# A change to a kernel

A Trainium2 kernel in raw Bass. Each change is traced through the code before it is run; then its result is given, and at the end why.

## The inputs

From the reference program:

~~~python
D_MODEL = 1024
BATCH = 1
SEQ = 256
DEPTH = 2
CHUNK = 64
Q_BLOCK = 128
NORM_EPS = 1e-6
RWKV_HEADS = 8
RWKV_HEAD_DIM = 64
RWKV_WIDTH = RWKV_HEADS * RWKV_HEAD_DIM
DECAY_LORA = 64
ICLR_LORA = 64
GATE_LORA = 128
DECAY_SCALE = math.exp(-0.5)
LNX_EPS = 64e-5
MLA_HEADS = 8
Q_LORA = 384
KV_LORA = 256
QK_NOPE = 64
QK_ROPE = 32
V_HEAD = 64
ROPE_THETA = 10000.0
D_FF = 2816
N_EXPERTS = 8
TOP_K = 2
D_FF_EXPERT = 3584
N_DENSE = (DEPTH + 1) // 2
N_MOE = DEPTH // 2
SHIFT_SIZES = (RWKV_WIDTH, RWKV_WIDTH, RWKV_WIDTH, DECAY_LORA, ICLR_LORA, GATE_LORA)
REST_SIZES = (Q_LORA, KV_LORA, QK_ROPE, D_MODEL, D_MODEL)
SHIFT_WIDTH = sum(SHIFT_SIZES)
IN_WIDTH = SHIFT_WIDTH + sum(REST_SIZES)
HEAD_DIM = 64
A_HEADS = 8
IDX_HEADS = 4
IDX_DIM = 64
TOPK_MAX = 256
B_HEADS = 4
B_VDIM = 2 * HEAD_DIM
D_A = A_HEADS * HEAD_DIM
D_B = B_HEADS * B_VDIM
FFN_HIDDEN = -(-8 * D_MODEL // (3 * 256)) * 256
EPS = 1e-6
DENSE_Q_BLOCK = 128
SPARSE_Q_BLOCK = 32
POS_OFFSET_MAX = 4096
def setup_inputs(seed=0):
    out = dict(first_inputs(seed))
    for name, value in second_inputs(seed + 1).items():
        if name != "x":
            out[name + "_2"] = value
    return out
def setup_inputs(seed=0):
    import zlib
    import numpy as np
    out = dict(_drawn_inputs(seed))
    spreads = {}
    factors = {'a0': 3.275,
     'k_k': 4.222,
     'lnx_g': 3.534,
     'lnx_b': 4.752,
     'q_norm': 7.506,
     'kv_norm': 3.501,
     'router_b': 3.096,
     'a_q_norm_2': 8.0,
     'a_k_norm_2': 8.0,
     'idx_k_norm_2': 3.684,
     'b_q_norm_2': 4.416,
     'b_k_norm_2': 4.991,
     'b_subln_2': 3.488}
    for name, (base, spread) in spreads.items():
        noise = np.random.default_rng([zlib.crc32(name.encode()), seed]).standard_normal(out[name].shape)
        drawn = base * np.exp(spread * noise) if base else spread * noise
        out[name] = __import__('jax').numpy.asarray(drawn.astype(out[name].dtype))
    for name, factor in factors.items():
        out[name] = (out[name] * factor).astype(out[name].dtype)
    return out
~~~

## The kernel

This version passes the check below. Parts that the changes do not touch are left out, as marked.

~~~python
import math
from contextlib import ExitStack
import numpy as np
import concourse.bass as bass
import concourse.mybir as mybir
F32 = mybir.dt.float32
I32 = mybir.dt.int32
ALU = mybir.AluOpType
ACT = mybir.ActivationFunctionType
AX = mybir.AxisListType
P = 128
T = 256
TT = T // P
D = 1024
KD = D // P
# ... lines 16 to 26 left out
EXPERTS = 8
FW = 256
SLOTS = 6
NB = 4
MLA_SCALE = 96 ** -0.5
HEAD_SCALE = 64 ** -0.5
# ... lines 33 to 47 stand in the diff
ROUND = 1.5 * 2 ** 23
CONST = {}
# ... lines 50 to 56 stand in the diff
V1 = {}
_at = 0
for _n, _w in [("ada_b0", 24), ("ada_b1", 24), ("norm_mix", 8), ("norm_ffn", 8), ("tshift_mu", 14), ("w0", 4),
# ... lines 60 to 84 left out
def constants():
    k = np.zeros((P, NCONST), np.float32)
    def put(name, a, rows=slice(0, P)):
        at, w = CONST[name]
        k[rows, at:at + w] = a
# ... lines 90 to 114 left out
    f32, f64 = np.float32(10000) ** (-np.arange(0, 32, 2, dtype=np.float32) / np.float32(32)), \
        np.float32(1) / np.float32(10000) ** (np.arange(0, 64, 2, dtype=np.float32) / np.float32(64))
    f[64:96, 0] = np.tile(f32, 2)
    f[:, 1] = np.tile(f64, 4)
    put("freq", f)
    put("eps", np.array([EPS, LNX_EPS, 1e-12], np.float32)[None, :])
# ... lines 121 to 127 stand in the diff
    def __init__(self, n):
        self.n, self.pos, self.done, self.per = n, 0, [0] * n, 0
    def next(self):
        b = self.pos % self.n
        self.pos += 1
# ... lines 133 to 136 left out
        self.pos = -(-self.pos // self.n) * self.n
        self.before, self.per = list(self.done), per
# ... lines 139 to 142 left out
def build(nc, A, out):
    ctx = ExitStack()
    with ctx:
        def sb(name, shape, dt=F32):
            return ctx.enter_context(nc.sbuf_tensor(name, shape, dt))
# ... lines 148 to 158 left out
        qa = sb("qa", [P, 6, T])
        sg = sb("sg", [P, 16, T])
        state = sb("state", [P, RJ, 64])
        xrhs = sb("xrhs", [P, 512])
        mod = sb("mod", [P, 24])
        mod_next = sb("mod_next", [P, 24])
        gain = sb("gain", [P, 8])
        cpad = sb("cpad", [P, KD, 43])
        small = sb("small", [P, 128])
        pc = sb("pc", [P, RJ, NCH])
# ... lines 169 to 175 stand in the diff
        ring_loaded = [sem(f"ring_loaded{i}") for i in range(SLOTS)]
        ring_used = [sem(f"ring_used{i}") for i in range(SLOTS)]
        filled = [sem(f"filled{i}") for i in range(NB + 4)]
        drained = [sem(f"drained{i}") for i in range(NB + 4)]
        dve_step, act_step = sem("dve_step"), sem("act_step")
        silu_ready = sem("silu_ready")
        acc_full = sem("acc_full")
        angles = sem("angles")
        selected, ids_ready, grouped, weighted = sem("selected"), sem("ids_ready"), sem("grouped"), sem("weighted")
        cw_copied = sem("cw_copied")
        y_full, y_drained = sem("y_full"), sem("y_drained")
# ... lines 187 to 225 left out
        sent, heard, used_banks = {}, {}, {}
        def one(name):
            sent[name] = sent.get(name, 0) + 1
            return 1
# ... lines 230 to 236 left out
            def read_out(key):
                b, k, per = used_banks[key]
                return drained[b], count(k + 1, per)
            def full(key):
                b, k, per = used_banks[key]
                return filled[b], count(k + 1, per)
            def stepped():
                steps[0] += 1
                return steps[0]
            return reg, count, next_of, read_out, full, stepped
        def psum_of(key):
            return area[used_banks[key][0]]
        def reader_of(key):
            return drained[used_banks[key][0]]
# ... lines 251 to 257 left out
        def c(name, lo=0, hi=None):
            a, w = CONST[name]
            return con[:, a + lo:a + (w if hi is None else hi)]
        def over(ap, n):
            return ap.unsqueeze(1).to_broadcast([ap.shape[0], n, ap.shape[-1]])
        ident, blk = c("ident"), c("blk")
# ... lines 264 to 305 left out
        sil = tiles(1, 4)
        hgT = W4[:, 0:KD * NJ * P].rearrange("p (k s) -> p k s", k=KD)
        y_at = KD * NJ * P
# ... lines 309 to 329 stand in the diff
        rl = W4[:, 12 * 1024:12 * 1024 + 1536].rearrange("p (h n) -> p h n", h=4)
        sc, wk, gt, eq = (W4[:, 14 * 1024 + i * 384:14 * 1024 + (i + 1) * 384] for i in range(4))
        selm = W4[:, 14 * 1024 + 1536:14 * 1024 + 1920]
# ... lines 333 to 335 left out
        oA2, oB2 = tiles(18, 4), tiles(19, 4)
        mrg2, tmp2 = tiles(12, 8), tiles(14, 4)
# ... lines 338 to 345 stand in the diff
            if tag[0] == "A":
                return sm2, pb2, pT2, oA2, selm, HEAD_SCALE, 8, 1
# ... lines 348 to 350 left out
        def _(pe):
            reg, count, next_of, read_out, full, stepped = counts_of("pe")
            banks, beside, slots = Turns(NB), ([3], [0] * 4), Turns(SLOTS)
            release = []
            def mm(o, lhsT, rhs, start=True, stop=True, last=False, skip=False):
                ins = nc.tensor.matmul(o, lhsT, rhs, start=start, stop=stop, skip_group_check=skip)
                if release and not last:
                    ins.then_inc(ring_used[release.pop(0)], 1)
                return ins
            def take(key):
                b, k, per = used_banks[key] = banks.next()
                if k or per:
                    pe.wait_ge(drained[b], count(k, per))
                return bank[b], filled[b]
            def take_beside(key, among=range(4)):
                at, used = beside
# ... lines 367 to 375 left out
            def piece(kc, n=None):
                s, k, per = slots.next()
                n = n or 2048 // kc
                pe.wait_ge(ring_loaded[s], count(k + 1, per) * 16)
                return s, (lambda k0, lo, hi: ring[:, s, k0 * n + lo:k0 * n + hi])
# ... lines 381 to 384 left out
            def sumsq(tag, groups, src=sq, take=take):
                pe.wait_ge(squared, next_of("squared"))
                for g, js in enumerate(groups):
                    t, f = take(tag + (g,))
                    contract(t[:, 0:T], len(js), lambda k: ones[:, :], lambda k: src[:, js[k], :]).then_inc(f, 1)
# ... lines 390 to 409 left out
            def attention(tag, q_of, k_of, v_of, rows, take_scores):
# ... lines 411 to 418 left out
                for hd in range(n):
# ... lines 420 to 431 left out
                    mm(t[rows(hd), P:T], v_of(hd, 1), pT[:, hd % 2, T:T + P], False, True, last=True,
                       skip=True).then_inc(f, 1)
            def norm_sums(tag, take=take):
                place = []
                def pair(p):
# ... lines 437 to 448 left out
            def project(tag, kt, src, pair=None):
                n = 2048 // kt
                for q in range(D // n):
                    s, w = piece(kt)
                    for m in range(n // P):
                        at = q * (n // P) + m
# ... lines 455 to 496 left out
            def ffn(key, pair):
                n = FF // FW
                for i in range(n):
                    ffn_up(key + (i,), i == 0)
                    for b in range(0 if i else 4):
                        mm(accum[:, 2 * b:2 * b + 2, :].rearrange("p m t -> p (m t)"), zeros, con[:, 0:512],
                           True, False, skip=True)
# ... lines 504 to 571 stand in the diff
                for a in range(TT):
                    for g in range(2):
                        t, f = take(("hnat", a, g))
                        for i in range(4):
                            ins = nc.tensor.transpose(t[:, i * P:(i + 1) * P], h[:, g * 4 + i, a * P:(a + 1) * P], ident)
# ... lines 577 to 583 left out
                mm(t[:, 16:24], ones[:, :], router["sel"](1), False, True, last=True).then_inc(f, 1)
                pe.wait_ge(*read_out(("hnat", 1, 1)))
                pe.wait_ge(grouped, next_of("grouped"))
                for lo, hi in GATHER:
                    for k in range(KD):
                        t, f = take(("gather", lo, k))
# ... lines 590 to 596 stand in the diff
                            ins = mm(t[:, n * T + a * P:n * T + (a + 1) * P],
                                     router[name](a)[:, r:r + 1].to_broadcast([P, P]), ident, last=True)
                    ins.then_inc(f, 1)
# ... lines 600 to 618 stand in the diff
                        ins.then_inc(acc_full, one("acc_full"))
                    if m in (3, 5, 7):
# ... lines 621 to 625 left out
            nc.tensor.transpose(t[:, 0:KD], c_rows, ident[0:KD, 0:KD]).then_inc(f, 1)
# ... lines 627 to 639 left out
            first = norm_sums(("n1", 0))
# ... lines 641 to 646 left out
            for v in range(3):
                t, f = take(("vec", v))
                nc.tensor.transpose(t[:, 0:P], vrow[:, v, :], ident).then_inc(f, 1)
            mod_columns(0, 0)
            for l in range(2):
                rest_at, mods_at, held = [0], [0], [None]
                def rest_tile():
# ... lines 654 to 659 left out
                    lo, M, at = tile
# ... lines 661 to 871 left out
            first = norm_sums(("m1", 0))
# ... lines 873 to 984 left out
        def _(act):
            reg, count, next_of, read_out, full, stepped = counts_of("act")
            def fn(o, i, f, **kw):
                return nc.scalar.activation(o, i, f, **kw)
# ... lines 989 to 992 left out
            def root(keys, buf, n, eps=0):
                at = 0
# ... lines 995 to 1064 left out
            for l in range(2):
# ... lines 1066 to 1179 left out
                fn(ysq[:, :, :], yT[:, :, :], ACT.Square).then_inc(squared, one("squared"))
# ... lines 1181 to 1203 left out
                else:
# ... lines 1205 to 1208 left out
                    for a in range(TT):
                        for g in range(2):
                            act.wait_ge(*full(("hnat", a, g)))
                            fn(h_nat[:, a, g * 512:(g + 1) * 512], psum_of(("hnat", a, g))[:, 0:512], ACT.Copy
                               ).then_inc(reader_of(("hnat", a, g)), 1)
                    for lo, hi in GATHER:
                        for k in range(0, KD, 2):
# ... lines 1216 to 1233 stand in the diff
            nc.scalar.activation(small[:, 4:8], psum_of(("lam",))[:, 0:4], ACT.Exp
                                 ).then_inc(reader_of(("lam",)), 1)
            x_squares()
            for l in range(2):
                root([(("m1", l, 0), 1)], rs, D)
                def head_squares(i):
                    g, n = HN_GROUPS[i]
                    fn(sq2[:, 0:n, :], qk[:, g:g + n, :], ACT.Square).then_inc(squared, one("squared"))
# ... lines 1242 to 1336 left out
        def _(dve):
            reg, count, next_of, read_out, full, stepped = counts_of("dve")
            gates = Turns(1)
            V = nc.vector
            def tt(o, a, b, op):
                return V.tensor_tensor(o, a, b, op)
            def ts(o, a, s1, s2=None, op0=ALU.mult, op1=ALU.add):
                return V.tensor_scalar(o, a, s1, s2, op0, op1) if s2 is not None else V.tensor_scalar(o, a, s1, None, op0)
            def stt(o, a, s, b, op0, op1):
                return V.scalar_tensor_tensor(out=o, in0=a, scalar=s, in1=b, op0=op0, op1=op1)
            MUL, ADD, SUB = ALU.mult, ALU.add, ALU.subtract
# ... lines 1348 to 1373 left out
            def attention(tag, lam=None):
# ... lines 1375 to 1385 left out
                def normed(u):
# ... lines 1387 to 1392 left out
                    if comps == 2 and u % 2:
# ... lines 1394 to 1397 left out
                        stt(p0[:, P:3 * P], p[:, P:3 * P], r[:, 1:2], p0[:, P:3 * P], MUL, ADD).then_inc(probs, one("probs"))
# ... lines 1399 to 1411 left out
            def pick(s, m, k, gt_, eq_, cum_, st):
                ts(gt_, s, m, op0=ALU.is_gt).then_inc(dve_step, 1)
                dve.wait_ge(dve_step, stepped())
                ts(eq_, s, m, op0=ALU.is_equal).then_inc(dve_step, 1)
                dve.wait_ge(dve_step, stepped())
                V.tensor_reduce(small[:, st:st + 1], gt_, AX.X, ADD).then_inc(dve_step, 1)
                dve.wait_ge(dve_step, stepped())
                ts(small[:, st:st + 1], small[:, st:st + 1], -1.0, float(k)).then_inc(dve_step, 1)
                dve.wait_ge(dve_step, stepped())
                n = s.shape[-1]
                V.tensor_tensor_scan(cum_, c("reset")[:, 1:2].to_broadcast([P, n]), eq_, 0.0, MUL, ADD).then_inc(dve_step, 1)
                dve.wait_ge(dve_step, stepped())
                ts(cum_, cum_, small[:, st:st + 1], op0=ALU.is_le).then_inc(dve_step, 1)
# ... lines 1425 to 1429 left out
            def gated_hidden(key, n):
                for i in range(n):
                    for m in range(2):
# ... lines 1433 to 1435 left out
                        _, k, per = gates.next()
                        dve.wait_ge(silu_ready, count(k + 1, per))
# ... lines 1438 to 1454 stand in the diff
                dve.wait_ge(selected, sent["selected"])
                dve.wait_ge(*full(("pos",)))
# ... lines 1457 to 1477 stand in the diff
                            ins = ts(pick_in[:, a, j * P + lo:j * P + hi], c("iota", at, at + hi - lo),
                                     router["posr"](a)[:, r:r + 1], op0=ALU.is_equal)
                ins.then_inc(grouped, one("grouped"))
                dve.wait_ge(router_exp, next_of("router_exp"))
                for a in range(TT):
                    tt(router["e"](a), router["e"](a), router["sel"](a), MUL).then_inc(dve_step, 1)
                    dve.wait_ge(dve_step, stepped())
                    V.tensor_reduce(small[:, 29:30], router["e"](a), AX.X, ADD).then_inc(dve_step, 1)
                    dve.wait_ge(dve_step, stepped())
                    V.reciprocal(small[:, 29:30], small[:, 29:30]).then_inc(dve_step, 1)
# ... lines 1488 to 1506 stand in the diff
            V.memset(ones[:, :], 1.0)
            V.memset(cpad[:, :, :], 0.0).then_inc(cpad_zeroed, one("cpad_zeroed"))
            V.memset(vrow[:, :, :], 0.0).then_inc(vectors_zeroed, one("vectors_zeroed"))
            def rotary_angles():
                dve.wait_ge(consts_in, next_of("consts_in", 16))
                dve.wait_ge(pos_in, next_of("pos_in", 32))
                V.tensor_copy(pos_f[:, 0:2, :], pos_i[:, :, :]).then_inc(dve_step, 1)
                dve.wait_ge(dve_step, stepped())
                for b in range(2):
                    for k, (add_turn, add_angle) in enumerate(((0.25, math.pi / 2), (0.0, 0.0))):
                        o = turn[:, 2 * b + k, :]
                        n_ = turns[:, 0, :]
                        ts(o, pos_f[:, b, :], c("freq")[:, b:b + 1]).then_inc(dve_step, 1)
                        dve.wait_ge(dve_step, stepped())
                        ts(n_, o, 1.0 / TWO_PI, add_turn).then_inc(dve_step, 1)
                        dve.wait_ge(dve_step, stepped())
                        ts(n_, n_, ROUND, op0=ADD).then_inc(dve_step, 1)
                        dve.wait_ge(dve_step, stepped())
                        ts(n_, n_, -ROUND, op0=ADD).then_inc(dve_step, 1)
                        dve.wait_ge(dve_step, stepped())
                        stt(o, n_, -TWO_PI_HI, o, MUL, ADD).then_inc(dve_step, 1)
                        dve.wait_ge(dve_step, stepped())
                        stt(o, n_, -(TWO_PI - TWO_PI_HI), o, MUL, ADD).then_inc(dve_step, 1)
                        dve.wait_ge(dve_step, stepped())
                        ts(o, o, add_angle, op0=ADD).then_inc(dve_step, 1)
                        dve.wait_ge(dve_step, stepped())
                        ts(o, o, 3.1415925, -3.1415925, ALU.min, ALU.max).then_inc(dve_step, 1)
                        dve.wait_ge(dve_step, stepped())
                ts(small[:, 126:127], turn[:, 0, 0:1], 1.0).then_inc(angles, one("angles"))
            for k in range(0, KD, 2):
                dve.wait_ge(*full(("xT", k)))
                t = psum_of(("xT", k))
                V.tensor_copy(x[:, k:k + 2, :], t[:, 0:512].rearrange("p (j t) -> p j t", t=T)).then_inc(reader_of(("xT", k)), 1)
            dve.wait_ge(*read_out(("xT", 6)))
            for l in range(2):
                if l == 0:
                    rotary_angles()
                    for v in range(3):
                        dve.wait_ge(*full(("vec", v)))
                        t = psum_of(("vec", v))
                        V.tensor_copy(pv[:, v, :], t[:, 0:P]).then_inc(reader_of(("vec", v)), 1)
# ... lines 1548 to 1716 left out
                tt(kpe[pe_rows, 1, :], qa[pe_rows, 5, :], rope[pe_rows, 0, :], MUL).then_inc(dve_step, 1)
# ... lines 1718 to 1721 left out
                V.tensor_copy(krot[pe_rows, :, :], kpe[pe_rows, 0:1, :].to_broadcast([32, 8, T])).then_inc(roped, one("roped"))
                for m in range(KD):
                    dve.wait_ge(*full(("ya", l, m)))
                    t = psum_of(("ya", l, m))
                    tt(mrg1[:, m, :], t[:, 0:T], sg[:, m, :], MUL).then_inc(reader_of(("ya", l, m)), 1)
# ... lines 1727 to 1729 left out
                for m in range(KD):
                    dve.wait_ge(*full(("yb", l, m)))
                    t = psum_of(("yb", l, m))
                    tt(tmp1[:, m % 4, :], t[:, 0:T], sg[:, 8 + m, :], MUL).then_inc(reader_of(("yb", l, m)), 1)
# ... lines 1734 to 1736 left out
                for m in range(KD):
                    dve.wait_ge(*full(("wo", l, m)))
                    t = psum_of(("wo", l, m))
                    stt(x[:, m, :], t[:, 0:T], mod[:, 16 + m:17 + m], x[:, m, :], MUL, ADD).then_inc(reader_of(("wo", l, m)), 1)
# ... lines 1741 to 1745 left out
                else:
                    for a in range(TT):
                        dve.wait_ge(*full(("logits", a)))
                        t = psum_of(("logits", a))
                        V.tensor_copy(router["lg"](a), t[:, 0:8]).then_inc(reader_of(("logits", a)), 1)
                        dve.wait_ge(*read_out(("logits", a)))
                        V.max(router["m8"](a), router["lg"](a)).then_inc(dve_step, 1)
                        dve.wait_ge(dve_step, stepped())
                        ins = ts(small[:, 24 + a:25 + a], router["m8"](a)[:, 0:1], -1.0)
                        if a == 0:
                            ins.then_inc(dve_step, 1)
# ... lines 1757 to 1772 stand in the diff
                    ins = stt(x[:, m, :], accum[:, m, :], mod[:, 16 + m:17 + m], x[:, m, :], MUL, ADD)
                    if m % 2:
                        ins.then_inc(x_ready, one("x_ready"))
                dve.wait_ge(x_ready, sent["x_ready"])
# ... lines 1777 to 1783 left out
            for l in range(2):
                tt(small[:, 8 + l:9 + l], small[:, 5 + 2 * l:6 + 2 * l], small[:, 4 + 2 * l:5 + 2 * l], SUB).then_inc(dve_step, 1)
                dve.wait_ge(dve_step, stepped())
                ts(small[:, 8 + l:9 + l], small[:, 8 + l:9 + l], -LAM_INIT[l], op0=ADD).then_inc(dve_step, 1)
                dve.wait_ge(dve_step, stepped())
            dve.wait_ge(x_ready, sent["x_ready"])
            for l in range(2):
                full_norm(("m1", l, 0), h, col2(l, "attn_norm", 0, 8), h_ready, "h_ready")
                for g, n in HN_GROUPS:
# ... lines 1793 to 1799 left out
                    dve.wait_ge(headscaled, sent["headscaled"])
# ... lines 1801 to 1876 left out
        def _(sp_):
            reg, count, next_of, read_out, full, stepped = counts_of("sp")
            slots = Turns(SLOTS)
            def load(src, kc, n):
                s, k, per = slots.next()
                if k or per:
                    sp_.wait_ge(ring_used[s], k + reg[0] * per if per else k)
                sp_.dma_start(ring[:, s, 0:kc * n].rearrange("p (c n) -> p c n", c=kc), src).then_inc(ring_loaded[s], 16)
            def rows(w):
# ... lines 1886 to 1904 left out
            for l in range(2):
# ... lines 1906 to 1910 left out
                for what in FILL_ALL:
                    if what == "R":
                        if tile % 2 == 0:
                            at, n, _ = B1_REST[tile // 2]
# ... lines 1915 to 1927 left out
                    ffn(A["ffn_w1"][0], A["ffn_w3"][0], A["ffn_w2"][0])
                else:
# ... lines 1930 to 1945 stand in the diff
            for l in range(2):
                for at, n, kind in B2_PIECES:
                    load(rows(A["w_in_2"][l])[:, :, at:at + n], 8, n)
# ... lines 1949 to 1954 left out
        def _(pool):
            def vector_in(v, row, src, n=P, col=0):
                r = src.shape[0] if len(src.shape) == 2 else 1
                pool.dma_start(vrow[row:row + r, v, col:col + n],
                               src if len(src.shape) == 2 else src.unsqueeze(0)).then_inc(vectors_in, 16)
# ... lines 1960 to 1976 left out
            for l in range(2):
                if l:
                    b, k, _ = used_banks["g", 0, 3]
# ... lines 1980 to 2001 left out
    arrays, A = {}, {}
# ... lines 2003 to 2005 left out
        A[name] = nc.dram_tensor(f"in_{name}_dram", a.shape, _mybir.dt.from_np(a.dtype), kind="ExternalInput").ap()
# ... lines 2007 to 2010 left out
~~~

## The check

Each version is built for the chip and then run in the instruction-level simulator with its race detector on. The run must end, and the outputs must be finite and agree with the reference within bounds. A version can fail by a data race, a semaphore race, a deadlock, NaN or inf, wrong values, a read of memory that it has not written, or a refusal by the build. The simulator fills memory that was never written with NaN and refuses most reads of bytes that still belong to an earlier tile.

## Change 1, to the kernel above

~~~diff
--- before.py
+++ after.py
@@ -33,15 +33,30 @@
 K_SEL = 64
 NEG = -1.0e30
 GONE = -3.0e38
-JOBS = [[(0, 128, 0, 0)], [(0, 128, 0, 128)], [(0, 128, 1, 0)], [(0, 128, 1, 128)],
-        [(0, 128, 2, 0)], [(0, 64, 2, 128), (64, 128, 7, 0)],
-        [(0, 128, 3, 0)], [(0, 128, 4, 0)], [(0, 128, 5, 0)], [(0, 128, 6, 0)]]
-GROUPS = [([0], [0, 1]), ([1], [2, 3]), ([2, 7], [4, 5]), ([3], [6]), ([4], [7]), ([5], [8]), ([6], [9])]
-PAIRS = GROUPS[0:2]
+PLACES = [256, 192, 128, 128, 128, 96, 96, 32, 32]
+JOBS = [[(0, 128, 0, 0)], [(0, 128, 0, 128)], [(0, 96, 5, 0), (96, 128, 7, 0)],
+        [(0, 128, 1, 0)], [(0, 64, 1, 128), (64, 128, 1, 128)], [(0, 96, 6, 0), (96, 128, 8, 0)],
+        [(0, 128, 2, 0)], [(0, 128, 3, 0)], [(0, 128, 4, 0)]]
+HALVED = 4
+GROUPS = [([0, 1], [2]), ([3, 4], [5]), ([], [6]), ([], [7]), ([], [8])]
 NJ = len(JOBS)
+ROW_AT = [0, 128, -96, 64]
 CHUNKS_E = FF_E // FW
 UNITS = [(g, i) for g in range(len(GROUPS)) for i in range(CHUNKS_E)]
 GATHER = [(0, 512), (512, 1024), (1024, NJ * P)]
+NP = len(PLACES)
+def columns_of(j):
+    return [(lo + a, min(lo + b, hi), r) for lo, hi, r, _ in JOBS[j] for a, b in ((0, 64), (64, 96)) if lo + a < hi] \
+        if len(JOBS[j]) > 1 else [(0, P, JOBS[j][0][2])]
+def places_of(j):
+    return sorted({r for _, _, r, _ in JOBS[j]})
+def up_pieces(g):
+    pair, singles = GROUPS[g]
+    order = [(w, JOBS[pair[0]][0][2]) for w in ("moe_w1", "moe_w3")] if pair else []
+    return order + [(w, r) for j in singles for w in ("moe_w1", "moe_w3") for r in places_of(j)]
+def down_pieces(g):
+    pair, singles = GROUPS[g]
+    return ([JOBS[pair[0]][0][2]] if pair else []) + [r for j in singles for r in places_of(j)]
 UNSEL = 1024.0
 TWO_PI = 2 * math.pi
 TWO_PI_HI = 6.28125
@@ -50,7 +65,7 @@
 _at = 0
 for _n, _w in [("ident", P), ("blk", P), ("strict", P), ("incl", P), ("lvl0t", P), ("lvl", 6 * P),
                ("rot64", P), ("rot96", 96), ("mla", 384), ("causal", 384), ("reset", T), ("freq", 2),
-               ("tri", P), ("iota", T), ("iota_p", 3), ("index", EXPERTS), ("pick_q", 12), ("eps", 3)]:
+               ("tri", P), ("iota", T), ("iota_p", 4), ("index", EXPERTS), ("pick_q", 12), ("eps", 3)]:
     CONST[_n] = (_at, _w)
     _at += _w
 NCONST = _at
@@ -121,7 +136,7 @@
     put("pick_q", i % 32 == np.arange(12)[None, :])
     put("tri", i < j)
     put("iota", np.arange(T)[None, :] + 0 * i)
-    put("iota_p", np.concatenate([i, i + P, np.where(i < 64, i + P, i - 64)], 1))
+    put("iota_p", np.concatenate([i + n for n in ROW_AT], 1))
     put("index", np.arange(EXPERTS)[None, :] + 0 * i)
     return k
 class Turns:
@@ -169,7 +184,7 @@
         iwt = sb("iwt", [P, TT, 4])
         up = sb("up", [P, 2, 512])
         rt = sb("rt", [P, 72])
-        rank_ids = sb("rank_ids", [P, EXPERTS], I32)
+        place_ids = sb("place_ids", [P, NP], I32)
         bank = [ctx.enter_context(nc.psum_tensor(f"bank{i}", [P, 512], F32)) for i in range(NB)]
         accum = ctx.enter_context(nc.psum_tensor("accum", [P, KD, T], F32))
         area = [b[:, :] for b in bank] + [accum[:, 2 * i:2 * i + 2, :].rearrange("p j t -> p (j t)") for i in range(4)]
@@ -309,21 +324,13 @@
         h_nat = W4[:, y_at + 4096:y_at + 6144].rearrange("p (a n) -> p a n", a=TT)
         pick_in = W4[:, y_at + 6144:y_at + 6144 + TT * NJ * P].rearrange("p (a s) -> p a s", a=TT)
         pick_out = sh[:, 0:NJ, :]
-        sil_e, hid_e, hidT = sg[:, 8:12, :], sg[:, 12:16, :], qa[:, 0:4, :]
+        sil_e, hid_e, hidT = sg[:, 4:10, :], sg[:, 10:16, :], qa[:, 0:2, :]
         rk = up[:, 0, :]
-        oneh, rtmp8 = (rk[:, i:i + 64].rearrange("p (r e) -> p r e", e=EXPERTS) for i in (128, 192))
+        oneh, ptmp, left = (rk[:, i:i + NP * EXPERTS].rearrange("p (r e) -> p r e", e=EXPERTS) for i in (128, 200, 272))
         def y_of(j):
             return W4[:, y_at + j * 1024:y_at + (j + 1) * 1024]
-        def y_bank(j):
-            g = [j in js for _, js in GROUPS].index(True)
-            js = GROUPS[g][1]
-            return js.index(j) if len(js) == 2 else (g + 1) % 2
-        def y_acc(j):
-            b = y_bank(j)
-            return accum[:, 4 * b:4 * b + 4, :].rearrange("p j t -> p (j t)")
-        def y_before(g):
-            mine = {y_bank(j) for j in GROUPS[g][1]}
-            return max([j + 1 for j in range(GROUPS[g][1][0]) if y_bank(j) in mine], default=0)
+        def y_part(n):
+            return accum[:, 4 * (n % 2):4 * (n % 2) + 4, :].rearrange("p j t -> p (j t)")
         qk, qkr = tiles(0, 20), tiles(5, 20)
         avn, bvn = (slot4(i).rearrange("p (a n) -> p a n", a=TT) for i in (10, 11))
         sq2, rs2, rtmp = sh[:, 0:4, :], sh[:, 4:8, :], sh[:, 8:12, :]
@@ -338,8 +345,9 @@
         router = dict(lg=lambda a: small[:, 32 + 8 * a:40 + 8 * a], m8=lambda a: small[:, 48 + 8 * a:56 + 8 * a],
                       e=lambda a: small[:, 64 + 8 * a:72 + 8 * a], comb=lambda a: small[:, 104 + 8 * a:112 + 8 * a],
                       sel=lambda a: rk[:, 8 * a:8 * a + 8], pos=lambda a: rk[:, 16 + 8 * a:24 + 8 * a],
-                      posr=lambda a: rk[:, 48 + 8 * a:56 + 8 * a], cwr=lambda a: rk[:, 64 + 8 * a:72 + 8 * a],
-                      unsel=rk[:, 96:112], key=rk[:, 32:40], rank=rk[:, 40:48], ids=rk[:, 80:88])
+                      posr=lambda a: rk[:, 344 + NP * a:344 + NP * a + NP],
+                      cwr=lambda a: rk[:, 362 + NP * a:362 + NP * a + NP],
+                      unsel=rk[:, 96:112], most=rk[:, 40:41], ids=rk[:, 380:380 + NP])
         def attention_plan(tag):
             if tag[0] == "mla":
                 return sm1, pb1, pT1, oT1, c("mla"), MLA_SCALE, 8, 1
@@ -504,68 +512,81 @@
                     if i:
                         ffn_down(key + (i - 1,), (i - 1) % 2)
                 ffn_last(key + (n - 1,), (n - 1) % 2, pair)
-            def expert_up_pair(g, i):
-                ts = [take(("gu", g, i, m)) for m in range(2)]
-                j = GROUPS[g][1][0]
-                for half in range(2):
-                    s, w = piece(8)
-                    for m, (b, f) in enumerate(ts):
+            def expert_up(g, i):
+                pair, singles = GROUPS[g]
+                if pair:
+                    ts = [take(("gu", g, i, m)) for m in range(2)]
+                    at, n = pair[0] * P, PLACES[JOBS[pair[0]][0][2]]
+                    for half in range(2):
+                        s, w = piece(8)
+                        for m, (b, f) in enumerate(ts):
+                            for k in range(KD):
+                                ins = mm(b[:, half * T:half * T + n], w(k, m * P, (m + 1) * P), hgT[:, k, at:at + n],
+                                         k == 0, k == KD - 1, last=half == 1 and k == KD - 1)
+                            if half:
+                                ins.then_inc(f, 1)
+                        release.append(s)
+                for j in singles:
+                    b, f = take(("gu", g, i, 2))
+                    for half in range(2):
+                        held = {r: piece(8) for r in places_of(j)}
                         for k in range(KD):
-                            ins = mm(b[:, half * T:(half + 1) * T], w(k, m * P, (m + 1) * P),
-                                     hgT[:, k, j * P:(j + 2) * P], k == 0, k == KD - 1, last=half == 1 and k == KD - 1)
-                        if half:
-                            ins.then_inc(f, 1)
-                    release.append(s)
-            def expert_up(g, i):
-                ranks, js = GROUPS[g]
-                ts = [take(("gu", g, i, t)) for t in range(len(js))]
-                for half in range(2):
-                    held = {}
-                    for j, (b, f) in zip(js, ts):
-                        for _, _, r, _ in JOBS[j]:
-                            if r not in held:
-                                held[r] = piece(8)
-                        for k in range(KD):
-                            for lo, hi, r, _ in JOBS[j]:
+                            for lo, hi, r in columns_of(j):
                                 ins = mm(b[lo:hi, half * FW:(half + 1) * FW], hgT[:, k, j * P + lo:j * P + hi],
                                          held[r][1](k, 0, FW), k == 0, k == KD - 1, last=half == 1 and k == KD - 1,
                                          skip=True)
-                        if half:
-                            ins.then_inc(f, 1)
-                    release.extend(s for s, _ in held.values())
+                        release.extend(s for s, _ in held.values())
+                    ins.then_inc(f, 1)
             def expert_turn(g, i):
-                for t, j in enumerate(GROUPS[g][1]):
-                    pe.wait_ge(*read_out(("gu", g, i, t)))
+                for j in GROUPS[g][1]:
+                    pe.wait_ge(*read_out(("gu", g, i, 2)))
                     b, f = take(("ht", j, i))
                     for m in range(2):
-                        ins = nc.tensor.transpose(b[:, m * P:(m + 1) * P],
-                                                  hid_e[:, 2 * (i % 2) + t, m * P:(m + 1) * P], ident)
+                        ins = nc.tensor.transpose(b[:, m * P:(m + 1) * P], hid_e[:, 3 * (i % 2) + 2, m * P:(m + 1) * P], ident)
                     ins.then_inc(f, 1)
+            parts = [0]
+            def next_part():
+                n = parts[0]
+                parts[0] += 1
+                if n > 1:
+                    pe.wait_ge(y_drained, n - 1)
+                return y_part(n)
             def expert_down(g, i):
-                if i == 0 and y_before(g):
-                    pe.wait_ge(y_drained, y_before(g))
-                held = {}
-                for t, j in enumerate(GROUPS[g][1]):
-                    for _, _, r, _ in JOBS[j]:
-                        if r not in held:
-                            held[r] = piece(2)
-                    pair = GROUPS[g] in PAIRS
-                    if not pair:
-                        pe.wait_ge(*read_out(("ht", j, i)))
+                pair, singles = GROUPS[g]
+                if pair:
+                    s, w = piece(2)
+                for t, j in enumerate(pair):
+                    o = next_part()
                     for k in range(2):
-                        if pair and t == 0:
+                        if t == 0:
                             pe.wait_ge(*read_out(("gu", g, i, k)))
-                        hT = hid_e[:, 2 * (i % 2) + k, t * P:(t + 1) * P] if pair else hidT[:, 2 * (i % 2) + t, k * P:(k + 1) * P]
+                        hT = hid_e[:, 3 * (i % 2) + k, :]
                         for n in range(2):
-                            for lo, hi, r, _ in JOBS[j]:
-                                ins = mm(y_acc(j)[lo:hi, n * 512:(n + 1) * 512], hT[:, lo:hi],
-                                         held[r][1](k, n * 512, (n + 1) * 512), i == 0 and k == 0, i == CHUNKS_E - 1 and k == 1, last=k == 1 and n == 1, skip=True)
-                    if i == CHUNKS_E - 1:
-                        ins.then_inc(y_full, one("y_full"))
-                release.extend(s for s, _ in held.values())
+                            if j == HALVED:
+                                ins = mm(o[64 * n:64 * n + 64, 0:512], hT[:, P:P + 64], w(k, n * 512, (n + 1) * 512),
+                                         k == 0, k == 1, last=k == 1 and n == 1, skip=True)
+                            else:
+                                ins = mm(o[:, n * 512:(n + 1) * 512], hT[:, t * P:(t + 1) * P], w(k, n * 512, (n + 1) * 512),
+                                         k == 0, k == 1, last=k == 1 and n == 1, skip=True)
+                    ins.then_inc(y_full, one("y_full"))
+                if pair:
+                    release.append(s)
+                for j in singles:
+                    o = next_part()
+                    held = {r: piece(2) for r in places_of(j)}
+                    pe.wait_ge(*read_out(("ht", j, i)))
+                    for k in range(2):
+                        for n in range(2):
+                            for lo, hi, r in columns_of(j):
+                                ins = mm(o[lo:hi, n * 512:(n + 1) * 512], hidT[:, i % 2, k * P + lo:k * P + hi],
+                                         held[r][1](k, n * 512, (n + 1) * 512), k == 0, k == 1, last=k == 1 and n == 1,
+                                         skip=True)
+                    ins.then_inc(y_full, one("y_full"))
+                    release.extend(s for s, _ in held.values())
             def combine(m, js):
                 for j in js:
-                    ins = mm(accum[:, m, :], y_of(j)[:, m * P:(m + 1) * P], pick_out[:, j, :], j == 0, j == NJ - 1,
+                    rows, at = (slice(0, P), m) if j != HALVED else (slice(0, 64), m) if m < 4 else (slice(64, P), m - 4)
+                    ins = mm(accum[:, m, :], y_of(j)[rows, at * P:(at + 1) * P], pick_out[rows, j, :], j == 0, j == NJ - 1,
                              last=j == NJ - 1, skip=True)
                 return ins
             def experts(norm):
@@ -590,7 +611,7 @@
                         contract(t[:, 0:hi - lo], TT, lambda a: h_nat[:, a, k * P:(k + 1) * P],
                                  lambda a: pick_in[:, a, lo:hi]).then_inc(f, 1)
                 pe.wait_ge(weighted, next_of("weighted"))
-                for r in range(EXPERTS):
+                for r in range(NP):
                     t, f = take(("row", r))
                     for n, name in enumerate(("posr", "cwr")):
                         for a in range(TT):
@@ -600,19 +621,21 @@
                 pe.wait_ge(*read_out(("gather", GATHER[-1][0], KD - 2)))
                 pe.wait_ge(*read_out(("gather", GATHER[-1][0], KD - 1)))
                 for n, (g, i) in enumerate(UNITS):
-                    pair = GROUPS[g] in PAIRS
-                    expert_up_pair(g, i) if pair else expert_up(g, i)
+                    expert_up(g, i)
                     if n:
                         expert_down(*UNITS[n - 1])
-                    if not pair:
-                        expert_turn(g, i)
-                pe.wait_ge(y_drained, NJ - 1)
-                pe.wait_ge(*read_out(("row", EXPERTS - 1)))
-                combine(0, range(NJ - 1))
+                    expert_turn(g, i)
+                pe.wait_ge(*read_out(("row", NP - 1)))
+                total = CHUNKS_E * NJ
+                pe.wait_ge(y_drained, total - 1)
+                early = [m for m in range(KD) if m // 4 != (total - 1) % 2]
+                for m in early[:3]:
+                    combine(m, range(NJ - 1))
                 expert_down(*UNITS[-1])
-                pe.wait_ge(y_drained, NJ)
+                combine(early[3], range(NJ - 1))
+                pe.wait_ge(y_drained, total)
                 for m in range(KD):
-                    if m:
+                    if m not in early:
                         combine(m, range(NJ - 1))
                     ins = combine(m, [NJ - 1])
                     if m % 2:
@@ -1216,18 +1239,19 @@
                             act.wait_ge(*full(("gather", lo, k)))
                             fn(hgT[:, k, lo:hi], psum_of(("gather", lo, k))[:, 0:hi - lo], ACT.Copy
                                ).then_inc(reader_of(("gather", lo, k)), 1)
-                    for r in range(EXPERTS):
+                    for r in range(NP):
                         act.wait_ge(*full(("row", r)))
                         fn(hid_e[:, r % 4, :], psum_of(("row", r))[:, T:2 * T], ACT.Copy).then_inc(cw_copied, one("cw_copied"))
-                    for n, (g, i) in enumerate(UNITS):
-                        for t, j in enumerate(GROUPS[g][1]):
+                    for g, i in UNITS:
+                        for t in (0, 1) if GROUPS[g][0] else ():
+                            n = PLACES[JOBS[GROUPS[g][0][0]][0][2]]
                             act.wait_ge(*full(("gu", g, i, t)))
-                            fn(sil_e[:, 2 * (i % 2) + t, :], psum_of(("gu", g, i, t))[:, 0:FW], ACT.Silu
-                               ).then_inc(silu_ready, 1)
-                        for t, j in enumerate(GROUPS[g][1]) if GROUPS[g] not in PAIRS else ():
+                            fn(sil_e[:, 3 * (i % 2) + t, 0:n], psum_of(("gu", g, i, t))[:, 0:n], ACT.Silu).then_inc(silu_ready, 1)
+                        for j in GROUPS[g][1]:
+                            act.wait_ge(*full(("gu", g, i, 2)))
+                            fn(sil_e[:, 3 * (i % 2) + 2, :], psum_of(("gu", g, i, 2))[:, 0:FW], ACT.Silu).then_inc(silu_ready, 1)
                             act.wait_ge(*full(("ht", j, i)))
-                            fn(hidT[:, 2 * (i % 2) + t, :], psum_of(("ht", j, i))[:, 0:FW], ACT.Copy
-                               ).then_inc(reader_of(("ht", j, i)), 1)
+                            fn(hidT[:, i % 2, :], psum_of(("ht", j, i))[:, 0:FW], ACT.Copy).then_inc(reader_of(("ht", j, i)), 1)
                 x_squares()
             root([(("nf", 0), 1)], rs, D)
             act.wait_ge(*full(("lam",)))
@@ -1438,17 +1462,23 @@
                         tt(hid[:, i % 2, m, :], t[:, T:2 * T], sil[:, b, :], MUL).then_inc(reader_of(key + (i, m)), 1)
             def ffn(key):
                 gated_hidden(key, FF // FW)
-            def drain_y(g):
-                for j in GROUPS[g][1]:
+            def add_y(g, i):
+                pair, singles = GROUPS[g]
+                for j in pair + singles:
+                    n = 512 if j == HALVED else D
                     dve.wait_ge(y_full, next_of("y_full"))
-                    V.tensor_copy(y_of(j), y_acc(j)).then_inc(y_drained, one("y_drained"))
-            def by_rank(dst, values):
-                tt(rtmp8, oneh, values.unsqueeze(1).to_broadcast([P, EXPERTS, EXPERTS]), MUL).then_inc(dve_step, 1)
-                dve.wait_ge(dve_step, stepped())
-                V.tensor_reduce(dst, rtmp8, AX.X, ADD).then_inc(dve_step, 1)
+                    part = y_part(sent.get("y_drained", 0))[:, 0:n]
+                    if i:
+                        ins = tt(y_of(j)[:, 0:n], part, y_of(j)[:, 0:n], ADD)
+                    else:
+                        ins = V.tensor_copy(y_of(j)[:, 0:n], part)
+                    ins.then_inc(y_drained, one("y_drained"))
+            def by_place(dst, values):
+                tt(ptmp, oneh, values.unsqueeze(1).to_broadcast([P, NP, EXPERTS]), MUL).then_inc(dve_step, 1)
+                dve.wait_ge(dve_step, stepped())
+                V.tensor_reduce(dst, ptmp, AX.X, ADD).then_inc(dve_step, 1)
                 dve.wait_ge(dve_step, stepped())
             def route():
-                square = [P, EXPERTS, EXPERTS]
                 for a in range(TT):
                     pick(router["lg"](a), router["m8"](a)[:, 1:2], 2, router["sel"](a), small[:, 88:96], small[:, 96:104], 28)
                 ts(router["unsel"], rk[:, 0:16], -UNSEL, UNSEL, MUL, ADD).then_inc(selected, one("selected"))
@@ -1457,21 +1487,30 @@
                 t = psum_of(("pos",))
                 tt(rk[:, 16:32], t[:, 0:16], router["unsel"], ADD).then_inc(dve_step, 1)
                 dve.wait_ge(dve_step, stepped())
-                stt(router["key"], t[:, 16:24], float(EXPERTS), c("index"), MUL, SUB).then_inc(reader_of(("pos",)), 1)
+                stt(left[:, 0, :], t[:, 16:24], float(EXPERTS), c("index"), MUL, SUB).then_inc(reader_of(("pos",)), 1)
                 dve.wait_ge(*read_out(("pos",)))
-                key, index = router["key"], c("index")
-                tt(rtmp8, key.unsqueeze(1).to_broadcast(square), key.unsqueeze(2).to_broadcast(square), ALU.is_gt
-                   ).then_inc(dve_step, 1)
-                dve.wait_ge(dve_step, stepped())
-                V.tensor_reduce(router["rank"], rtmp8, AX.X, ADD).then_inc(dve_step, 1)
-                dve.wait_ge(dve_step, stepped())
-                tt(oneh, router["rank"].unsqueeze(1).to_broadcast(square), index.unsqueeze(2).to_broadcast(square),
-                   ALU.is_equal).then_inc(dve_step, 1)
-                dve.wait_ge(dve_step, stepped())
-                by_rank(router["ids"], index)
-                V.tensor_copy(rank_ids[:, :], router["ids"]).then_inc(ids_ready, one("ids_ready"))
+                for r, rows in enumerate(PLACES):
+                    V.tensor_reduce(router["most"], left[:, r, :], AX.X, ALU.max).then_inc(dve_step, 1)
+                    dve.wait_ge(dve_step, stepped())
+                    ts(oneh[:, r, :], left[:, r, :], router["most"], op0=ALU.is_equal).then_inc(dve_step, 1)
+                    dve.wait_ge(dve_step, stepped())
+                    if r < NP - 1:
+                        stt(left[:, r + 1, :], oneh[:, r, :], -float(EXPERTS * rows), left[:, r, :], MUL, ADD).then_inc(dve_step, 1)
+                        dve.wait_ge(dve_step, stepped())
+                by_place(router["ids"], c("index"))
+                V.tensor_copy(place_ids[:, :], router["ids"]).then_inc(ids_ready, one("ids_ready"))
+                shape = [P, NP, EXPERTS]
+                V.tensor_copy(rk[:, 48:56], left[:, 0, :]).then_inc(dve_step, 1)
+                dve.wait_ge(dve_step, stepped())
+                tt(left, left, rk[:, 48:56].unsqueeze(1).to_broadcast(shape), SUB).then_inc(dve_step, 1)
+                dve.wait_ge(dve_step, stepped())
                 for a in range(TT):
-                    by_rank(router["posr"](a), router["pos"](a))
+                    stt(ptmp, left, 1.0 / EXPERTS, router["pos"](a).unsqueeze(1).to_broadcast(shape), MUL, ADD).then_inc(dve_step, 1)
+                    dve.wait_ge(dve_step, stepped())
+                    tt(ptmp, ptmp, oneh, MUL).then_inc(dve_step, 1)
+                    dve.wait_ge(dve_step, stepped())
+                    V.tensor_reduce(router["posr"](a), ptmp, AX.X, ADD).then_inc(dve_step, 1)
+                    dve.wait_ge(dve_step, stepped())
                 for j, parts in enumerate(JOBS):
                     for lo, hi, r, at in parts:
                         for a in range(TT):
@@ -1488,19 +1527,19 @@
                     dve.wait_ge(dve_step, stepped())
                     ts(router["comb"](a), router["e"](a), small[:, 29:30]).then_inc(dve_step, 1)
                     dve.wait_ge(dve_step, stepped())
-                    by_rank(router["cwr"](a), router["comb"](a))
+                    by_place(router["cwr"](a), router["comb"](a))
                 ts(small[:, 30:31], small[:, 29:30], 1.0).then_inc(weighted, one("weighted"))
                 for lo, hi in GATHER:
                     for k in range(1, KD, 2):
                         dve.wait_ge(*full(("gather", lo, k)))
                         V.tensor_copy(hgT[:, k, lo:hi], psum_of(("gather", lo, k))[:, 0:hi - lo]
                                       ).then_inc(reader_of(("gather", lo, k)), 1)
-                for r in range(EXPERTS):
+                for r in range(NP):
                     dve.wait_ge(*full(("row", r)))
                     dve.wait_ge(cw_copied, next_of("cw_copied"))
                     b = psum_of(("row", r))
                     for j, lo, hi, at in [(j, lo, hi, at) for j, parts in enumerate(JOBS) for lo, hi, q, at in parts if q == r]:
-                        n = 2 if hi - lo < P else at // P
+                        n = ROW_AT.index(at - lo)
                         ins = stt(pick_out[lo:hi, j, :], b[lo:hi, 0:T], c("iota_p", n, n + 1)[lo:hi, :],
                                   hid_e[lo:hi, r % 4, :], ALU.is_equal, MUL)
                     ins.then_inc(reader_of(("row", r)), 1)
@@ -1757,16 +1796,17 @@
                             dve.wait_ge(dve_step, stepped())
                     ins.then_inc(logits_ready, one("logits_ready"))
                     route()
-                    for n, (g, i) in enumerate(UNITS):
-                        for t, j in enumerate(GROUPS[g][1]):
+                    for u, (g, i) in enumerate(UNITS):
+                        for t in ((0, 1) if GROUPS[g][0] else ()) + (2,):
+                            n = FW if t == 2 else PLACES[JOBS[GROUPS[g][0][0]][0][2]]
                             dve.wait_ge(*full(("gu", g, i, t)))
                             _, k, per = gates.next()
                             dve.wait_ge(silu_ready, count(k + 1, per))
-                            tt(hid_e[:, 2 * (i % 2) + t, :], psum_of(("gu", g, i, t))[:, FW:2 * FW],
-                               sil_e[:, 2 * (i % 2) + t, :], MUL).then_inc(reader_of(("gu", g, i, t)), 1)
-                        if i == 0 and g:
-                            drain_y(g - 1)
-                    drain_y(len(GROUPS) - 1)
+                            tt(hid_e[:, 3 * (i % 2) + t, 0:n], psum_of(("gu", g, i, t))[:, FW:FW + n],
+                               sil_e[:, 3 * (i % 2) + t, 0:n], MUL).then_inc(reader_of(("gu", g, i, t)), 1)
+                        if u:
+                            add_y(*UNITS[u - 1])
+                    add_y(*UNITS[-1])
                 for m in range(KD):
                     if m % 2 == 0:
                         dve.wait_ge(acc_full, next_of("acc_full"))
@@ -1930,16 +1970,15 @@
                     sp_.wait_ge(ids_ready, next_of("ids_ready"))
                     expert = {}
                     def expert_down(g, i):
-                        for r in GROUPS[g][0]:
+                        for r in down_pieces(g):
                             load(A["moe_w2"][0, bass.ds(expert[r], 1), i * FW:(i + 1) * FW, :].rearrange(
                                 "o (c p) n -> p (o c) n", p=P), 2, D)
                     for n, (g, i) in enumerate(UNITS):
-                        for r in GROUPS[g][0] if i == 0 else ():
-                            expert[r] = sp_.value_load(rank_ids[0:1, r:r + 1], min_val=0, max_val=EXPERTS - 1)
-                        for w in ("moe_w1", "moe_w3"):
-                            for r in GROUPS[g][0]:
-                                load(A[w][0, bass.ds(expert[r], 1), :, i * FW:(i + 1) * FW].rearrange(
-                                    "o (c p) n -> p (o c) n", p=P), 8, FW)
+                        for r in down_pieces(g) if i == 0 else ():
+                            expert[r] = sp_.value_load(place_ids[0:1, r:r + 1], min_val=0, max_val=EXPERTS - 1)
+                        for w, r in up_pieces(g):
+                            load(A[w][0, bass.ds(expert[r], 1), :, i * FW:(i + 1) * FW].rearrange(
+                                "o (c p) n -> p (o c) n", p=P), 8, FW)
                         if n:
                             expert_down(*UNITS[n - 1])
                     expert_down(*UNITS[-1])
~~~

### Trace

1. The diff, hunk by hunk.
 - Constants: PLACES (9 row capacities) replaces ranks. JOBS has 9 entries, GROUPS 5, and HALVED is 4. ROW_AT and the piece helpers are new.
 - `iota_p` grows from 3 to 4 columns. `rank_ids` becomes `place_ids [P, 9]`.
 - Views: `sil_e` is sg 4:10, `hid_e` is sg 10:16, `hidT` is qa 0:2. `oneh`, `ptmp`, `left` and the changed router fields lie in `rk`. `y_part(n)` is half of `accum`.
 - PE: `expert_up`, `expert_turn`, `next_part`, `expert_down`, `combine`, the row loop and the tail.
 - ACT: row copies, Silu and `ht` copies.
 - DVE: `add_y`, `by_place`, the greedy routing, the row loop and the gates.
 - SP: `place_ids` loads and piece order.

2. `rk` layout. The fields are sel 0:16, pos 16:32, most 40, a copy at 48:56, unsel 96:112, oneh 128:200, ptmp 200:272, left 272:344, posr 344:362, cwr 362:380 and ids 380:389. The row is 512 wide, so nothing overlaps.

3. Greedy routing. `left[:, 0]` is 8·count − index. Each trip reduces to `most`, compares, and, except in the last, subtracts 8·rows, with a `dve_step` wait after each instruction. Could two experts tie? Subtracting multiples of 8 keeps the residues −index mod 8 distinct, so `is_equal` marks one expert. Later, `left − left[0]` is −8·(rows already given), so posr is pos minus those rows. Unselected tokens carry +1024. With eight equal counts of 64, places 0 to 6 take seven experts and the two 32-row places split the last one.

4. Row offsets. `at - lo` gives 0, 128, 0 and −96 for jobs 0 to 2, then 0, and 128 and 64 for job 4. All four values are in ROW_AT. Partition ranges are 0:96, 96:128, 0:64 and 64:128. For job 4 both halves hold the same 64 tokens, which `HALVED` uses for output columns 0:512 and 512:1024. The arithmetic agrees.

5. Ring order. Group 0 loads w1 of place 0, w3 of place 0, w1 of 5, w1 of 7, w3 of 5, w3 of 7. PE's `piece` calls come in that order. Down pieces are 0, 5, 7 on both sides. So the orders match.

6. Up projections in PSUM. `columns_of(2)` is (0,64,5), (64,96,5), (96,128,7), so each output starts on a quadrant. Half 1's `k == 0` clears written-bits over a bank where half 0 has already finished. A finished group needs only its data, which the Trainium skill's PSUM page says is kept.

7. Partial buffers. `next_part` for n = 2 waits `y_drained` ≥ 1, so part 0 has left buffer 0. For the last part, n = 125, it waits ≥ 124, so part 123 has left buffer 1. Can PE and DVE block each other here? In unit u, PE issues up(u) before down(u−1). The DVE gates of u need only up(u) and Silu, after which `add_y(u−1)` drains. No cycle follows.

8. `add_y` reads and rewrites `y_of(j)`. With three jobs per group the previous write is part n−3, and `y_full` for n implies parts through n−2 are drained. In groups 2 to 4 each unit has one job, so the previous write of `y_of(6)` is part n−1. Does a DVE wait cover it? `y_full` for n implies only `y_drained` ≥ n−1, that is, parts up to n−2. The gate of the next unit stands between the two, but nothing waits for part n−1's add. The Trainium skill's VectorE page says a same-engine read-after-write is not made safe by the drain, yet also that one intervening DVE op removed the staleness. This stays open as a possible race.

9. The tail of `experts`. CHUNKS_E is 3584/256 = 14, so `total` = 14·9 = 126. (total − 1) % 2 = 1, so `early` is [0, 1, 2, 3], which is buffer 0 of `accum`. PE waits `y_drained` ≥ 125, and DVE reaches that in `add_y(*UNITS[68])` without needing part 125. Ordering against the drains is sound.

10. The early combines' banks. `accum` is [P, 8, 256] in F32, and `accum[:, m, :]` is 1 KiB per partition. So m = 0 and 1 share one 2 KiB bank, and m = 2 and 3 share the next. The calls are
 `for m in early[:3]: combine(m, range(NJ - 1))`
 then `expert_down(*UNITS[-1])`, then `combine(early[3], range(NJ - 1))`, and only afterwards `combine(m, [NJ - 1])` for each m. In `combine`, start is `j == 0` and stop is `j == NJ - 1`. After the early part, m = 0 therefore has jobs 0 to 7 summed and its group is still open.

11. Does the start of m = 1 disturb m = 0? `combine(1, ...)` opens with j = 0 and start True, writing `accum[:, 1, :]` over all 128 partitions. The PSUM page says such a start clears the written-bits of the whole 2 KiB bank on the quadrants written, and a later matmul without it overwrites where the bit is clear. The remaining matmuls of m = 1 set bits only on columns 256:512 of the bank. Columns 0:256 keep their data with bits clear.

12. Following it to the end: in the final loop m = 0 is in `early`, so only `combine(0, [8])` runs, with start False. Its bits are clear, so it overwrites the sum of jobs 0 to 7 with job 8 alone. For m = 1 the bits are set, so the sum is right. The start of m = 3 likewise clears m = 2, and `combine(2, [8])` overwrites. For m = 4 to 7 each m finishes before the next begins, so those are right. Does an opening matmul elsewhere protect the bank? `ffn` opens each bank once over both m with `zeros`, but `experts` has no such line in the diff, and `combine` starts per m itself. `skip=True` also takes these calls out of the group check. The old tail ran only `combine(0, ...)` early and completed it before m = 1 started.

13. Effect: `x[:, 0]` and `x[:, 2]` in the MoE layer receive only place 4's contribution (job 8 is `(0, 128, 4, 0)`). Eight of nine jobs are lost for 256 of the 1024 features, and the values stay finite.

14. Forecast: the bit clearing in steps 10 to 12 is certain on every schedule, since PE issues these matmuls in program order. The `add_y` read in step 8 is only a possible race. The version is expected to finish with finite, wrong outputs.

Verdict before the run: it gives wrong values (chance of passing: 3 in 100).

### Result

The version failed with a data race.

~~~text
RaceCondition: Single-core race (core 0)
WRITE(sg) without proper synchronization with prior op READ(sg) which is DVE instruction #768, but this WRITE is only synchronized with DVE instructions through #766.
Prior Instruction I-15396 : DVE TensorScalarPtr wait:S[cw_copied]>=9 out=[dt.float32@sh_set+345344:[[3584, 32], [1, 256]]] in=[dt.float32@bank1_set+49152:[[512, 32], [1, 256]], dt.float32@con_set+297668:[[3069, 32], [1, 1]], dt.float32@sg_set+395776:[[4096, 32], [1, 256]]] op0=AluOpType.is_equal reverse0=False op1=AluOpType.mult reverse1=False apply_transpose=False is_tensor_scalar_addr=False is_scalar_tensor_tensor=True is_tensor_tensor_scan=False negate_second_output=False  update:S[drained1]++1
Current Instruction I-15399 : DVE TensorTensor wait:S[silu_ready]>=23 out=[dt.float32@sg_set+2560:[[4096, 128], [1, 256]]] in=[dt.float32@bank2_set+256:[[512, 128], [1, 256]], dt.float32@sg_set+1024:[[4096, 128], [1, 256]]] op=AluOpType.mult  update:S[drained2]++1
~~~

## Trying a fix

I-15396 (DVE #768) is the row loop's `stt` for place 8. It reads `hid_e[96:128, 8 % 4, :]`: 395776 = 96·4096 + 2560, tile 10 of `sg`. I-15399, the first unit's gate, overwrites offset 2560. NP = 9, from `for r in range(NP)`, brings slot 0 back last. The gate's bank2 and I-15396's bank1 put rows 5 to 8 in banks 2, 3, 0, 1; PE took banks 2 and 3, so only rows 5 and 6 (#766) are covered. DVE must wait for its row 8 read; one wait before the units covers every slot. The same slip is step 8's: single-job `add_y` reads part n−1's result uncovered, so it waits on `y_drained`. Steps 10 to 12 hold too: with sums left open in `combine`, the starts are here to open a bank once, hence `m % 2 == 0`.

~~~diff
--- before.py
+++ after.py
@@ -587,5 +587,6 @@
                 for j in js:
                     rows, at = (slice(0, P), m) if j != HALVED else (slice(0, 64), m) if m < 4 else (slice(64, P), m - 4)
-                    ins = mm(accum[:, m, :], y_of(j)[rows, at * P:(at + 1) * P], pick_out[rows, j, :], j == 0, j == NJ - 1,
+                    ins = mm(accum[:, m, :], y_of(j)[rows, at * P:(at + 1) * P], pick_out[rows, j, :],
+                             j == 0 and m % 2 == 0, j == NJ - 1,
                              last=j == NJ - 1, skip=True)
                 return ins
@@ -1470,4 +1471,5 @@
                     part = y_part(sent.get("y_drained", 0))[:, 0:n]
                     if i:
+                        dve.wait_ge(y_drained, sent["y_drained"])
                         ins = tt(y_of(j)[:, 0:n], part, y_of(j)[:, 0:n], ADD)
                     else:
@@ -1797,4 +1799,5 @@
                     ins.then_inc(logits_ready, one("logits_ready"))
                     route()
+                    dve.wait_ge(*read_out(("row", NP - 1)))
                     for u, (g, i) in enumerate(UNITS):
                         for t in ((0, 1) if GROUPS[g][0] else ()) + (2,):
~~~

Both new waits end on the increment of a DVE instruction already issued, and PE's `take` had waited for what `drained` counts before it, so neither can deadlock, and each reaches exactly the earlier access. In every bank the even m starts first over all 128 partitions; the odd m then finds clear bits on its own columns, overwrites once and adds, and nothing clears the even m's bits afterwards. The remaining risk is a further fault in left-out code or in the routing that the first race hid; the printed counts agree. Chance of passing: 83 in 100.

The patched version passed the check.

The run reported no race and the values agree; the patched version was not run on a chip. It cures all three faults, keeping the change, but no run tested a hunk alone. "each reaches exactly the earlier access" is false: in three-job groups, where step 8 shows the earlier write covered already, the new wait also counts the two adds between, of which `y_full` had covered only the first.

## Why change 1 failed

The rule that decides the case is that queue order alone does not order a DVE compute instruction's write after an earlier one's read; the message itself applies it to two DVE instructions. In the old kernel eight rows ended at slot 3. Slot 0's last reader was row 4, whose bank the first gate's `take` waited for. For a chip, the VectorE page's held model (a model) makes the gate wait: its output starts in quadrant 0 and the `stt`'s in quadrant 3. So likely only the checker objects to this pair.

The trace in hindsight. No step visited the reuse of `hid_e`. Step 1 lists the row loop and the gates, but no later step put `hid_e[:, r % 4, :]` beside `hid_e[:, 3 * (i % 2) + t, 0:n]` and counted the banks through `take`.

Steps 10 to 12 hold: they found a separate fault, the start for m = 1 clearing the bits of m = 0. It was never run to its outcome, because the race stops the check earlier. The patched version removes it with `j == 0 and m % 2 == 0`.

Step 8 also reached a real gap in the single-job groups, likely a second race, but left it merely "possible" by weighing what the chip does with one intervening op. The patched version adds a `y_drained` wait there. Step 14's forecast that the version would finish with wrong outputs is false: it ranked a fault at the layer's end first without asking which one is met earlier.

To carry over. When a change alters the trip count of a loop over rotating slots in a shared buffer, recount which trip last reads each slot and which semaphore wait covers that read before the next writer, even on the same engine.
